# A change to a kernel

A Trainium2 kernel in Tile. Each change is traced through the code before it is run; then its result is given, and at the end why.

## The inputs

From the reference program:

~~~python
D_MODEL = 1024
BATCH = 1
SEQ = 512
DEPTH = 1
NSA_HEADS = 8
NSA_KV_GROUPS = 2
NSA_REP = NSA_HEADS // NSA_KV_GROUPS
NSA_HEAD_DIM = 64
CMP_LEN = 32
CMP_STRIDE = 16
SLC_LEN = 64
SLC_TOPK = 8
WIN_LEN = 512
Q_BLK = 128
SEL_Q_BLK = 64
FORCE_SCORE = 1.0e4
NEG = -1.0e30
GDN_HEADS = 4
GDN_HEAD_DIM = 128
GDN_CONV = 4
GDN_CHUNK = 64
FFN_DIM = 2816
FFN_CONV = 3
DEEPNORM_ALPHA = (2.0 * DEPTH) ** 0.25
DEEPNORM_BETA = (8.0 * DEPTH) ** -0.25
LN_EPS = 1e-5
RMS_EPS = 1e-6
NSA_Q_W = NSA_HEADS * NSA_HEAD_DIM
NSA_KV_W = NSA_KV_GROUPS * NSA_HEAD_DIM
GDN_W = GDN_HEADS * GDN_HEAD_DIM
IN_WIDTHS = (NSA_Q_W, NSA_KV_W, NSA_KV_W, NSA_KV_W, NSA_KV_W, NSA_KV_W, NSA_KV_W,
             3 * NSA_HEADS, 3 * GDN_W, GDN_HEADS, GDN_HEADS, GDN_W, 2 * D_MODEL)
IN_WIDTH = sum(IN_WIDTHS)
kernel_name = "nsa_gdn_gated_hybrid_deepnorm"
~~~

The reference program's inputs, by name, type and shape:

~~~text
x: float32 [1, 512, 1024]
w_in: float32 [1, 1024, 5408]
nsa_cmp_pos: float32 [1, 2, 32, 64]
nsa_cmp_w1: float32 [1, 2, 2048, 64]
nsa_cmp_w2: float32 [1, 2, 64, 64]
w_nsa_out: float32 [1, 512, 1024]
gdn_conv_w: float32 [1, 4, 1536]
gdn_a_log: float32 [1, 4]
gdn_dt_bias: float32 [1, 4]
gdn_norm_w: float32 [1, 128]
w_gdn_out: float32 [1, 512, 1024]
w_o: float32 [1, 1024, 1024]
ln1_g: float32 [1, 1024]
ln1_b: float32 [1, 1024]
ffn_w_up: float32 [1, 1024, 5632]
ffn_conv_w: float32 [1, 3, 5632]
ffn_w_down: float32 [1, 2816, 1024]
ln2_g: float32 [1, 1024]
ln2_b: float32 [1, 1024]
~~~

## The kernel

This version passes the check below. Parts that the changes do not touch are left out, as marked.

~~~python
import itertools
import math
from contextlib import ExitStack
import numpy as np
import concourse.bass as bass
import concourse.tile as tile
from concourse import mybir
from concourse._compat import with_exitstack
F32 = mybir.dt.float32
F32R = mybir.dt.float32r
AF = mybir.ActivationFunctionType
OP = mybir.AluOpType
AX = mybir.AxisListType
PSUM = bass.MemoryType.PSUM
S = 512
D = 1024
KD = 8
# ... lines 18 to 20 left out
NF = 22
NP = NF // 2
# ... lines 23 to 61 left out
def layout(a):
# ... lines 63 to 65 left out
    units = lambda w: w.reshape(w.shape[0] // 128, 128, w.shape[1] // 128, 128).transpose(2, 1, 0, 3)
    w_in = g("w_in")[0]
    widths = (512, 128, 128, 128, 128, 128, 128, 24, 1536, 4, 4, 512, 2048)
    at = np.cumsum((0,) + widths)
    col = [w_in[:, at[i]:at[i + 1]] for i in range(13)]
    q, ck, cv, sk, sv, wk, wv, ng, qkv, be, de, gg, mg = col
    tiles = []
    for h in range(4):
        for i in (1, 0, 2):
            tiles.append(qkv[:, i * 512 + h * 128:i * 512 + (h + 1) * 128])
        tiles.append(gg[:, h * 128:(h + 1) * 128])
    tiles += [ck, cv]
    for i in (slice(0, 64), slice(64, 128)):
        tiles.append(np.concatenate([sk[:, i], wk[:, i]], axis=1))
# ... lines 80 to 85 left out
    up = units(g("ffn_w_up")[0]).reshape(2, NF, 128, 8, 128).transpose(1, 2, 0, 3, 4)
    w1 = g("nsa_cmp_w1")[0].reshape(2, 16, 2, 64, 64).transpose(2, 3, 1, 0, 4).reshape(128, 16, 2, 64)
    w2 = g("nsa_cmp_w2")[0]
    pos = g("nsa_cmp_pos")[0].reshape(2, 16, 2, 64).transpose(2, 3, 0, 1).reshape(128, 2, 16)
    ch = lambda w, n: w.reshape(w.shape[0], n, 128).transpose(2, 1, 0)
    gcw = ch(g("gdn_conv_w")[0], 12).reshape(128, 3, 4, 4)
    d = {
# ... lines 93 to 98 left out
        "w2": np.concatenate([np.concatenate([w2[0], w2[0]], axis=1),
                              np.concatenate([w2[1], w2[1]], axis=1)], axis=0),
        "pos": pos,
        "tiny": np.concatenate([gcw.reshape(128, 48), np.broadcast_to(g("gdn_a_log").reshape(1, 4), (128, 4)),
                                np.broadcast_to(g("gdn_dt_bias").reshape(1, 4), (128, 4)),
                                g("gdn_norm_w")[0].reshape(128, 1)], axis=1),
        "wm": wm.reshape(8, 128, 8, 128),
        "wo": g("w_o")[0].reshape(4, 2, 128, 2, 512).transpose(1, 2, 3, 0, 4),
        "up": up,
        "fcw": ch(g("ffn_conv_w")[0], 44),
        "down": g("ffn_w_down")[0].reshape(NF // 2, 2, 128, 2, 512).transpose(3, 0, 2, 1, 4),
        "lnr": np.stack([g("ln1_g")[0], g("ln1_b")[0], g("ln2_g")[0], g("ln2_b")[0]]),
    }
    return {k: np.ascontiguousarray(v) for k, v in d.items()}
LAG = 1
PRE = 150
LATE = 2500
SHIFT = {'q0': -145, 'a0': -3160, 'b0': -2897, 'a1': -1567, 'b1': -1214, 'a2': -669, 'q3': -440, 'j3': -2154, 'a4': -1760, 'g2': 2211, 'o2': -4563, 'i1': -138, 'b5': -1422, 'y2': 402, 'q1': -8014, 'g1': -1551, 'y3': 8737, 'y1': 59, 'b3': -1705, 'k0': 2, 'm2': -8060, 'g3': 1693, 'b6': 0, 'v2': -39, 'j1': -105, 'm0': -4343, 'b7': -399, 'o3': 198, 'y0': 69, 'q2': 1367, 'g4': -13060, 'm3': -869, 'v0': 51, 'j0': -3953, 'v1': 20, 'o1': -5670, 'v3': 718, 'o0': -2311, 'n2': -8069, 'g0': -2749, 'b2': 104, 'k1': -1999, 'j2': 125, 'p0': 153, 'a3': -126, 'm1': -2337, 'n3': -71, 'n1': -1122, 'i0': -1387, 'a5': -724, 'p1': -116, 'i2': -116, 'i3': 286, 'n0': -13, 'a6': -114, 'g5': 541, 'b4': 688, 'a7': 1553, 'w2': 6, 'w3': 139, 'w1': -1280, 'w0': 197, 'c': -18}
# ... lines 117 to 123 stand in the diff
    nc = tc.nc
    V, A, G, PE = nc.vector, nc.scalar, nc.gpsimd, nc.tensor
    def E(name, h, d="V"):
        return {"V": V, "G": G, "A": A}[ENGINE.get(f"{name}{h}", d)]
    def bc(ap, shape):
        return ap.to_broadcast(shape)
    class Rows:
        def __init__(self, st, name, bufs, **kw):
            self.small = st.enter_context(tc.tile_pool(name=name + "_s", bufs=bufs, **kw))
            st.callback(self.fill)
            self.big = st.enter_context(tc.tile_pool(name=name, bufs=bufs, **kw))
            self.bufs, self.used = bufs, {}
        def tile(self, shape, dt, name, tag=None, bufs=None):
            kw = {"name": name}
            if tag is not None:
                kw["tag"] = tag
            if bufs is not None:
                kw["bufs"] = bufs
            n = 4 * math.prod(shape[1:])
            if n % 256 == 0:
                return self.big.tile(list(shape), dt, **kw)
            n, m = -(-n // 32) * 32, bufs or self.bufs
            self.used[tag or name] = max(n * m, self.used.get(tag or name, 0))
            return self.small.tile(list(shape), dt, **kw)
        def fill(self):
            left = -sum(self.used.values()) % 256
            if left:
                self.small.tile([128, left // 4], F32, name="rest")
    psum = lambda name, bufs: ctx.enter_context(tc.tile_pool(name=name, bufs=bufs, space=PSUM))
    for side, n in (("left", 128), ("right", 224)):
        edge = ctx.enter_context(tc.tile_pool(name="edge_" + side, bufs=1, side=side))
        edge.tile([128, n // 4], F32, name="edge_" + side)
    cp = Rows(ctx, "consts", 1)
    wp = ctx.enter_context(tc.tile_pool(name="stream", bufs=2))
    early = ExitStack()
    pool = lambda st, **kw: st.enter_context(tc.tile_pool(**kw))
    xp = pool(early, name="xp", bufs=1, side="left")
    ph1 = ExitStack()
    nsa = Rows(ph1, "nsa", 1, side="right")
    sp = Rows(ph1, "slots", 1, side="right")
    def slot(tag, name, shape=(128, 512), dt=F32):
        return sp.tile(list(shape), dt, name=name, tag=tag, bufs=BUFS[tag])
    ps1 = ExitStack()
    pg = ps1.enter_context(tc.tile_pool(name="pg", bufs=BUFS["pg"], space=PSUM))
    ps0 = ExitStack()
    pb = ps0.enter_context(tc.tile_pool(name="pb", bufs=1, space=PSUM))
    gps = lambda shape=(128, 512): pg.tile(list(shape), F32, name="gps")
    dps = lambda shape=(128, 512): pd.tile(list(shape), F32, name="dps")
    aps = lambda shape=(128, 512): pa.tile(list(shape), F32, name="aps")
    xh = xp.tile([128, KD, S], F32R, name="xh")
    xl = xp.tile([128, KD, S], F32R, name="xl")
    ess = ExitStack()
    es = pool(ess, name="es", bufs=1, side="left")
    def load_all():
        xr = [es.tile([128, S], F32, name=f"xr{k}") for k in range(KD)]
        raw = [es.tile([128, 2, 288], F32, name=f"wB{k}") for k in range(KD // 2)]
        for k in range(KD):
            n = 2 if k < 2 else 1
            for i in range(n):
                ts = slice(i * S // n, (i + 1) * S // n)
                nc.sync.dma_start(out=xr[k][:, ts], in_=d["xT"][:, k, ts])
                if i == 0 and k < 2:
                    nc.sync.dma_start(out=raw[0][:, k], in_=d["wB"][:, k, :])
                elif i == 0 and k % 2 == 0:
                    nc.sync.dma_start(out=raw[k // 2], in_=d["wB"][:, k:k + 2, :])
        return xr, [r[:, i] for r in raw for i in range(2)]
    def split_block(k, xr, raw):
        wh = wp.tile([128, 288], F32R, name="wh", bufs=BUFS["wh"])
        wl = wp.tile([128, 288], F32R, name="wl", bufs=BUFS["wl"])
        n = 2 if k < 2 else 1
        for i in range(n):
            ts = slice(i * S // n, (i + 1) * S // n)
            A.activation(xh[:, k, ts], xr[:, ts], AF.Copy)
            if i == 0:
                if k == 0:
                    V.tensor_copy(wh, raw)
                else:
                    A.activation(wh, raw, AF.Copy)
                V.tensor_tensor(wl, raw, wh.bitcast(F32), op=OP.subtract)
            V.tensor_tensor(xl[:, k, ts], xr[:, ts], xh[:, k, ts].bitcast(F32), op=OP.subtract)
        return wh, wl
    def split_w(src, shape, eng, first=A):
        raw = wp.tile(shape, F32, name="raw", bufs=BUFS["raw"])
        nc.sync.dma_start(out=raw, in_=src)
        half = shape[1] // 2
        hi, lo = [], []
        for i in range(2):
            r = raw[:, i * half:(i + 1) * half]
            wh = wp.tile([128, half] + list(shape[2:]), F32R, name="wh", bufs=BUFS["wh"])
            if first is A:
                A.activation(wh, r, AF.Copy)
            else:
                first.tensor_copy(wh, r)
            wl = wp.tile([128, half] + list(shape[2:]), F32R, name="wl", bufs=BUFS["wl"])
            eng.tensor_tensor(wl, r, wh.bitcast(F32), op=OP.subtract)
            hi += [wh[:, k] for k in range(half)]
            lo += [wl[:, k] for k in range(half)]
        return hi, lo
    def product(ps, w, m, n):
        (wh, wl), (mh_, ml_) = w, m
        first = None
        for k in range(n):
            i = PE.matmul(ps, wh[k], mh_(k), start=(k == 0), stop=False)
            first = first or i
            PE.matmul(ps, wh[k], ml_(k), start=False, stop=False)
            PE.matmul(ps, wl[k], mh_(k), start=False, stop=(k == n - 1))
        return first
    HOLD = {}
    dr = ctx.enter_context(tc.tile_pool(name="sums", bufs=1, space=bass.MemoryType.DRAM))
    wsum = [dr.tile([128, NP, S], F32, name=f"wsum{i}") for i in range(4)]
    osum = [dr.tile([128, TT, S], F32, name=f"osum{i}") for i in range(4)]
    FIRST = {}
    def sums_o():
        o = d["wo"]
        todo = [(0, o[0, :, 0], 0), (1, o[0, :, 1], 0), (0, o[0, :, 1], 1), (1, o[1, :, 1], 1), (2, osum[1], 0), (2, o[0, :, 0], 1),
# ... lines 239 to 244 stand in the diff
        return d["down"][c, :, :, r, :].rearrange("j p c -> p j c")
    def sums(n, after):
        todo = [[(0, w_block(0, 0), 0), (1, w_block(0, 1), 0)], [(0, w_block(0, 1), 1)], [(1, w_block(1, 1), 1)],
                [(2, wsum[1], 0)], [(2, w_block(0, 0), 1)], [(3, wsum[2], 0)], [(3, w_block(1, 0), 1)]][n]
        for to, src, add in todo:
            i = G.dma_start(out=wsum[to], in_=src, **({"accum_op": OP.add} if add else {}))
            tc.add_manual_dep(i.ins, after.ins.name, mybir.DependencyInfo(
                mybir.DependencyClass.NoSync, mybir.DependencyReason.SCHED_ONLY), reason="its predecessor has landed")
    def gemm_t(u, eng=None, after=None):
        w = split_w(d["wT"][u], [128, KD, 128], E("ws", u, "G"), E("wh", u, "A"))
        ps = gps()
        FIRST[u] = first = product(ps, w, (lambda k: xh[:, k, :], lambda k: xl[:, k, :]), KD)
        if after is not None:
            tc.add_manual_dep(first.ins, after.ins.name, mybir.DependencyInfo(
                mybir.DependencyClass.NoSync, mybir.DependencyReason.SCHED_ONLY), reason="its rows have no room before")
        return ps
    def rsqrt(o, i, n):
        G.tensor_tensor(o, i, minus_half[:, :n], op=OP.pow)
# ... lines 263 to 265 left out
    def token_major():
        pss = [pb.tile([128, 288], F32, name=f"pb{t}") for t in range(TT)]
        xr, raw = load_all()
        for k in range(KD):
            wh, wl = split_block(k, xr[k], raw[k])
            for t in range(TT):
                ts = slice(t * 128, (t + 1) * 128)
                PE.matmul(pss[t], xh[:, k, ts], wh, start=(k == 0), stop=False)
                PE.matmul(pss[t], xh[:, k, ts], wl, start=False, stop=False)
                PE.matmul(pss[t], xl[:, k, ts], wh, start=False, stop=(k == KD - 1))
        for t in range(TT):
            ps = pss[t]
            hi = vcat[:, t, :, :, 0, :]
            src = ps[:, :256].rearrange("p (a b c) -> p a b c", a=2, b=2)
            A.activation(hi, src, AF.Copy)
            V.tensor_tensor(vcat[:, t, :, :, 1, :], src, hi.bitcast(F32), op=OP.subtract)
            A.activation(gsig[:, t, :], ps[:, 256:280], AF.Tanh, scale=0.5)
            A.activation(bd[:, t, :], ps[:, 280:288], AF.Copy)
        V.tensor_scalar(gsig, gsig, 0.5, 0.5, op0=OP.mult, op1=OP.add)
# ... lines 285 to 288 left out
    for i in range(8):
        PE.matmul(idle[:, :128], still, still, start=True, stop=True)
    token_major()
    ps0.close()
    ess.close()
# ... lines 294 to 296 left out
    fcw = cp.tile([128, 2 * NF, 3], F32, name="fcw")
# ... lines 298 to 306 left out
    with tc.high_priority(offset=-PRE):
        V.tensor_copy(upper_r, C["upper"])
        G.tensor_copy(same_r, C["same"])
        V.tensor_scalar(gnw, gnw, 0.5, None, op0=OP.mult)
    minus_half = cp.tile([128, 8], F32, name="minus_half")
    V.memset(minus_half, -0.5)
    with tc.high_priority(offset=-LATE):
        nc.sync.dma_start(out=fcw, in_=d["fcw"])
        V.tensor_scalar(fcw[:, NF:, :], fcw[:, NF:, :], 0.5, None, op0=OP.mult)
# ... lines 316 to 322 left out
    def decays():
        sm = lambda name: nsa.tile([128, TT, GH], F32, name=name)
        tb = sm("tb")
        A.activation(tb, bd[:, :, 0:4], AF.Tanh, scale=0.5)
        V.tensor_scalar(hbeta, tb, 0.25, 0.25, op0=OP.mult, op1=OP.add)
        V.tensor_scalar(beta, tb, 0.5, 0.5, op0=OP.mult, op1=OP.add)
# ... lines 329 to 333 left out
        A.activation(e, ay, AF.Exp, scale=-1.0)
        z = sm("sz")
        V.tensor_scalar(z, e, 2.0, None, op0=OP.add)
        V.reciprocal(z, z)
        V.tensor_tensor(z, z, e, op=OP.mult)
        z2 = sm("sz2")
        V.tensor_tensor(z2, z, z, op=OP.mult)
        acc = sm("sacc")
# ... lines 342 to 345 left out
        V.tensor_tensor(acc, acc, z, op=OP.mult)
        V.scalar_tensor_tensor(acc, y, 0.0, acc, op0=OP.max, op1=OP.add)
# ... lines 348 to 351 left out
        V.tensor_tensor(gdl, gdec, gdh.bitcast(F32), op=OP.subtract)
        ps = dps()
# ... lines 354 to 360 left out
    def conv_silu(ps, w, o, key, h):
        acc = slot("in", "acc")
        A.activation(acc, ps, AF.Copy, scale=w[:, 3:4])
# ... lines 364 to 373 left out
        A.activation(th, acc, AF.Tanh, scale=0.5)
# ... lines 375 to 430 left out
    def gdn_mid(h):
# ... lines 432 to 439 left out
        PE.matmul(pe, upper_r, grh, start=True, stop=False)
        PE.matmul(pe, upper_r, grl, start=False, stop=True)
# ... lines 442 to 450 left out
        at = st["at"] = slot("st", "at", c4)
        for c2 in range(2):
# ... lines 453 to 456 left out
            cs = slice(c2 * 2, c2 * 2 + 2)
# ... lines 458 to 461 left out
    def gdn_tri(h):
        st = HS[h]
        m = st["m"]
        lo = slot("mid", "lo", c4)
        E("lo", h).tensor_tensor(lo, m, bc(C["low"][:, None, :], c4), op=OP.mult)
# ... lines 467 to 471 left out
        for r0, n in ((8, 16), (0, 8)):
            rs = slice(r0, r0 + 8)
            sh = (128, TT, 8, n)
            pl = dps(sh)
# ... lines 476 to 481 left out
        xs = sp.tile([128, TT, 16], F32, name="xs", bufs=2)
        E("xs", h).tensor_copy(xs, bc(C["row"][:, None, :], (128, TT, 16)))
# ... lines 484 to 491 left out
    def gdn_inv(h):
        st = HS[h]
        m, z = st["m"], st["z"]
        px = dps(c4)
# ... lines 496 to 498 left out
        half = lambda t: t.rearrange("p c (b two j) -> p c b two j", two=2, j=16)[:, :, :, 1, :]
        py = dps((128, TT, 64))
# ... lines 501 to 504 left out
        pz = dps((128, TT, 64))
# ... lines 506 to 510 left out
        px = dps(c4)
# ... lines 512 to 515 left out
        py = dps((128, TT, 32))
# ... lines 517 to 520 left out
        A.activation(ym[f2[0]], py[f2[0]], AF.Copy, scale=-1.0)
        V.tensor_scalar(ym[f2[1]], py[f2[1]], -1.0, None, op0=OP.mult)
        pz = dps((128, TT, 32))
# ... lines 524 to 528 left out
        px = dps((64, TT, 64))
# ... lines 530 to 534 left out
        py = dps((64, TT, 64))
# ... lines 536 to 538 left out
        A.activation(ym, py, AF.Copy, scale=-1.0)
        pz = dps((64, TT, 64))
# ... lines 541 to 543 left out
    def gdn_out(h):
        st = HS[h]
        kq, kd, vb, at, z, gk = (st[k] for k in ("kq", "kd", "vb", "at", "z", "gk"))
# ... lines 547 to 581 left out
    def gdn_gate(h):
# ... lines 583 to 586 left out
        A.activation(gt, pgt, AF.Tanh, scale=0.5)
        gs = slot("out", "gs")
        V.scalar_tensor_tensor(gs, gt, 1.0, pgt, op0=OP.add, op1=OP.mult)
# ... lines 590 to 596 left out
        V.tensor_tensor(t, cq, cq, op=OP.mult)
        V.scalar_tensor_tensor(t, t, 1.0 / 128, so[:, 0], op0=OP.mult, op1=OP.mult)
        V.tensor_scalar(t, t, RMS_EPS, None, op0=OP.add)
        rsqrt(t, t, TT)
        V.tensor_tensor(t, t, cq, op=OP.mult)
        y = slot("out", "y", c4)
        rowscale(E("y", h), y, ot, so[:, 2, :, None])
        py = dps(c4)
# ... lines 605 to 609 left out
        ps = gemm_t(18 + g, after=HOLD.get("k") if g else None)
# ... lines 611 to 622 left out
        ps = gemm_t(20 + pr, after=HOLD.get(2 * pr - 3))
# ... lines 624 to 636 left out
    def compressed():
# ... lines 638 to 640 left out
        w2 = ct.tile([128, 128], F32, name="w2")
# ... lines 642 to 654 left out
        for i in range(2):
            w1.append(wp.tile([128, 8, 128], F32, name="raw", bufs=BUFS["raw"]))
            nc.sync.dma_start(out=w1[i], in_=d["w1"][:, 8 * i:8 * i + 8].rearrange("p a b c -> p a (b c)"))
        ph = aps()
# ... lines 659 to 668 left out
        V.tensor_tensor(t, u, u, op=OP.mult)
        V.tensor_scalar(t, t, 0.044715, 1.0, op0=OP.mult, op1=OP.add)
        V.tensor_tensor(t, t, u, op=OP.mult)
        A.activation(t, t, AF.Tanh, scale=GELU_C)
        V.scalar_tensor_tensor(u, t, 1.0, u, op0=OP.add, op1=OP.mult)
# ... lines 674 to 693 left out
    def cmp_attn(g):
        sh = (128, TT, 4, 32)
        ps = aps(sh)
# ... lines 697 to 704 left out
        V.tensor_reduce(mx, s, axis=AX.X, op=OP.max)
# ... lines 706 to 709 left out
        V.tensor_reduce(sm, s, axis=AX.X, op=OP.add)
# ... lines 711 to 716 left out
        hi = nsa.tile([128, S], F32R, name="pch")
        lo = nsa.tile([128, S], F32R, name="pcl")
        pf = pt.rearrange("p a b -> p (a b)")
        A.activation(hi, pf, AF.Copy)
        V.tensor_tensor(lo, pf, hi.bitcast(F32), op=OP.subtract)
# ... lines 722 to 726 left out
    UNITS = [((0, 0), (1, 0)), ((0, 1), (1, 1)), ((0, 2),), ((0, 3),), ((1, 2),), ((1, 3),)]
    POUT = {}
    def scores(h, u):
        g = h // 4
        slope = 2.0 ** -(h + 1)
        parts = UNITS[u]
        w = 512 // len(parts)
        ps = aps((128, len(parts), w))
# ... lines 735 to 738 left out
        brs, ts = slice(br, br + len(parts)), slice(t * 128, n)
        PE.matmul(ps[:, :, :n], Q2[h][:, ts], KK[g][0][:, brs, :n], start=True, stop=False)
        HOLD["k"] = HOLD[h] = PE.matmul(ps[:, :, :n], Q2[h][:, ts], KK[g][1][:, brs, :n], start=False, stop=True)
        for i, (br, t) in enumerate(parts):
            n = (t + 1) * 128
            V.tensor_tensor_reduce(out=s[:, i, :n], in0=ps[:, i, :n], in1=C["alibi"][:, 512 - n:], scale=-slope,
                                   scalar=3.0e38, op0=OP.add, op1=OP.min, accum_out=mn[:, 0, i:i + 1])
            A.activation(s[:, i, :n], s[:, i, :n], AF.Exp, scale=-1.0, bias=mn[:, 0, i:i + 1],
                         accum_out=mn[:, 1, i:i + 1])
        V.reciprocal(mn[:, 2, :], mn[:, 1, :])
        for i, (br, t) in enumerate(parts):
            n = (t + 1) * 128
            e = E(f"p{u}", h)
            sc = gsig[:, t, (br + 1) * 8 + h:(br + 1) * 8 + h + 1]
            if e is A:
                V.tensor_tensor(mn[:, 2, i:i + 1], mn[:, 2, i:i + 1], sc, op=OP.mult)
                A.activation(s[:, i, :n], s[:, i, :n], AF.Copy, scale=mn[:, 2, i:i + 1])
# ... lines 756 to 758 left out
    def flip(h, u, s):
        g = h // 4
        if h % 4 == 0 and u == 0:
            for j in range(4):
                rs = slice(32 * j, 32 * j + 32)
                G.tensor_copy(vm[rs, j], vcb[rs, g].rearrange("p a b -> p (a b)").bitcast(F32))
        parts = UNITS[u]
        br, t = parts[0]
        n = t + 1
        pt = aps((128, len(parts), n, 128))
        for i in range(len(parts)):
            for k in range(n):
                PE.transpose(pt[:, i, k, :], s[:, i, k * 128:(k + 1) * 128], ident)
        own = (slice(br, br + len(parts)), slice(t, 4 * t + 1, 3))
        th, tl = pth[:, own[0], own[1], :], ptl[:, own[0], own[1], :]
        A.activation(th, pt, AF.Copy)
        V.tensor_tensor(tl, pt, th.bitcast(F32), op=OP.subtract)
# ... lines 776 to 780 left out
        for k in range(4):
            c = min(k, 2)
            w = vcat[:, k, br, g].rearrange("p a b -> p (a b)")
            for i, src in enumerate((pth, ptl)):
                PE.matmul(pout[:, 128 * c:], w, src[:, br, 3 * k + c:3 * k + 4, :],
# ... lines 786 to 789 left out
        for i in range(2):
            PE.matmul(pout, vm[:, j], PC[g][i], start=False, stop=(i == 1))
# ... lines 792 to 799 left out
    def attn(h, us):
        for u in us:
# ... lines 802 to 804 left out
            late.append((h, u, s))
# ... lines 806 to 809 left out
    def merge(i, pl):
        ps = gemm_t(24 + i)
        t = pl.tile([128, S], F32, name="mt", bufs=BUFS["mg" if pl is mgp else "mr"])
        A.activation(t, ps, AF.Tanh, scale=0.5)
        MG[i] = t
    pd = ps1.enter_context(tc.tile_pool(name="pd", bufs=BUFS["pd"], space=PSUM))
    pa = ps1.enter_context(tc.tile_pool(name="pa", bufs=BUFS["pa"], space=PSUM))
    po = ps1.enter_context(tc.tile_pool(name="po", bufs=1, space=PSUM))
    decays()
    yo = mgp = None
    at = 0
    for step in ORDER:
        f = {"c": compressed, "k": keys, "q": queries, "p": cmp_attn, "a": lambda h: attn(h, (0, 1, 2)), "b": lambda h: attn(h, (3, 4, 5)),
             "i": gdn_k, "j": gdn_q, "v": gdn_v, "m": gdn_mid, "n": gdn_tri, "w": gdn_inv, "y": gdn_gate,
             "o": gdn_out, "g": lambda i: merge(i, mgp)}[step[0]]
        with tc.high_priority(offset=-(at + SHIFT.get(step, 0))):
            p0 = tc.tile_snap_priority()
            f(*[int(i) for i in step[1:]])
            at += tc.tile_snap_priority() - p0
        if step == "c":
# ... lines 830 to 835 stand in the diff
    ps1.close()
    mix = ExitStack()
    mx = pool(mix, name="mx", bufs=1, side="right")
    mh = mx.tile([128, KD, S], F32R, name="mh")
    ml = mx.tile([128, KD, S], F32R, name="ml")
    wos = ExitStack()
    wop = pool(wos, name="wop", bufs=1, side="right")
    mid = ExitStack()
    mg2 = pool(mid, name="mg2", bufs=1, side="right")
    yoh = mg2.tile([128, 2 * GH, S], F32R, name="yoh")
    ps2 = ExitStack()
    pm = ps2.enter_context(tc.tile_pool(name="pm", bufs=2, space=PSUM))
    pg = ps2.enter_context(tc.tile_pool(name="pg2", bufs=2, space=PSUM))
    gps = lambda shape=(128, 512): pg.tile(list(shape), F32, name="gps")
    ah = wop.tile([128, 3, TT, 256], F32R, name="ah")
    al = wop.tile([128, 3, TT, 256], F32R, name="al")
    ob = []
    def o_load():
        n = len(ob)
        src = [d["wo"][0, :, 0], d["wo"][1, :, 0], osum[0], osum[2], d["wo"][1, :, 1], osum[1], osum[3]][n // 2]
        raw = wp.tile([128, 2, S], F32, name="raw", bufs=BUFS["raw"])
        nc.sync.dma_start(out=raw, in_=src[:, n % 2 * 2:n % 2 * 2 + 2, :])
        hi = wop.tile([128, 2, S], F32R, name="woh", bufs=BUFS["wo"])
        lo = wop.tile([128, 2, S], F32R, name="wol", bufs=BUFS["wo"])
        A.activation(hi, raw, AF.Copy)
        V.tensor_tensor(lo, raw, hi.bitcast(F32), op=OP.subtract)
        ob.append((hi, lo))
    def split(hi, lo, x):
        A.activation(hi, x, AF.Copy)
        V.tensor_tensor(lo, x, hi.bitcast(F32), op=OP.subtract)
    yol = []
    for i in range(8):
        src = (oT + yT)[i]
        A.activation(yoh[:, i, :], src, AF.Copy)
        yol.append(yo_tile("yol", F32R))
        V.tensor_tensor(yol[i], src, yoh[:, i, :].bitcast(F32), op=OP.subtract)
    done = BUFS["mg"]
    for m in range(8):
        while done < min(16, max(2 * m + 4, BUFS["mg"] + 2)):
            merge(done, mg2)
            done += 1
        wh, wl = split_w(d["wm"][m], [128, KD, 128], V)
        t = []
        for b in range(2):
            ps = pm.tile([128, S], F32, name=f"pm{b}")
            product(ps, (wh[4 * b:], wl[4 * b:]), (lambda k: yoh[:, 4 * b + k, :], lambda k: yol[4 * b + k]), 4)
            v = MG.pop(2 * m + b)
            V.scalar_tensor_tensor(v, v, 1.0, ps, op0=OP.add, op1=OP.mult)
            t.append(v)
        V.tensor_tensor(t[0], t[0], t[1], op=OP.add)
        j = m // 2
        if m % 2 == 0:
            even = t[0]
            split(mh[:, m, :256], ml[:, m, :256], even[:, :256])
            s = wop.tile([128, 256], F32, name="as", bufs=2)
            V.tensor_tensor(s, even[:, :256], even[:, 256:], op=OP.subtract)
            split(mh[:, m, 256:], ml[:, m, 256:], s)
        else:
            odd = t[0]
            split(mh[:, m, :], ml[:, m, :], odd)
            s0, s1, s3 = even[:, 256:], even[:, :256], odd[:, :256]
            V.tensor_tensor(s0, s0, odd[:, 256:], op=OP.subtract)
            split(ah[:, 0, j], al[:, 0, j], s0)
            V.tensor_tensor(s1, s0, s1, op=OP.subtract)
# ... lines 900 to 902 left out
        if 1 <= m <= BUFS["wo"]:
            o_load()
    mid.close()
    early.close()
    ps2.close()
    ln = Rows(ctx, "ln", 1, side="left")
    x1 = ln.tile([128, TT, D], F32, name="x1")
    wxs = ExitStack()
    wx = pool(wxs, name="wx", bufs=1, side="left")
# ... lines 912 to 917 left out
    def layer_norm(r, gb, st, after=lambda i: None, halves=(0, 1)):
# ... lines 919 to 926 left out
        for i in halves:
            cs = slice(i * 512, (i + 1) * 512)
# ... lines 929 to 935 left out
    def x1_parts(t, i):
        ts = slice(t * 128, (t + 1) * 128)
        pt = pt3.tile([128, 4, 128], F32, name="pt")
        for j in range(4):
            PE.transpose(pt[:, j, :], x1[:, t, (4 * i + j) * 128:(4 * i + j + 1) * 128], ident)
        hi, lo = mh[:, 4 * i:4 * i + 4, ts], ml[:, 4 * i:4 * i + 4, ts]
        A.activation(hi, pt, AF.Copy)
        V.tensor_tensor(lo, pt, hi.bitcast(F32), op=OP.subtract)
# ... lines 944 to 946 left out
    for t in range(TT):
        nc.sync.dma_start(out=x1[:, t, :], in_=d["x"][t * 128:(t + 1) * 128, :])
        A.activation(x1[:, t, :], x1[:, t, :], AF.Copy, scale=ALPHA)
    st1 = [ln.tile([128, 2, 6], F32, name=f"sa{t}") for t in range(TT)]
    def o_product(a, ps, fresh, n):
        for j in range(TT):
# ... lines 953 to 955 left out
            for t in range(2):
                ts = slice(t * 128, t * 128 + 128)
                for i, (x, y) in enumerate(((0, 0), (0, 1), (1, 0))):
                    PE.matmul(ps[t], a[x](j)[:, ts], w[y][:, j % 2, :], start=fresh and j == 0 and i == 0,
                              stop=j == TT - 1 and i == 2, skip_group_check=True)
    def o_add(t, i, ps, f, done=False):
        r = x1[:, t, i * 512:(i + 1) * 512]
        V.scalar_tensor_tensor(r, ps, f, r, op0=OP.mult, op1=OP.add)
        if done:
            V.bn_stats(out=st1[t][:, i, :], in_=r)
    def pure_o(m, cs):
        return (lambda j: mh[:, 2 * j + m, cs]), (lambda j: ml[:, 2 * j + m, cs])
    def sum_o(s):
        return (lambda j: ah[:, s, j]), (lambda j: al[:, s, j])
    lo_, hi_ = slice(0, 256), slice(256, 512)
# ... lines 971 to 998 left out
    wos.close()
    NE = 2
    fws = ExitStack()
    fw = pool(fws, name="fw", bufs=1, side="left")
    first = {}
    for p in range(NE):
        for b in range(2):
            raw = wp.tile([128, KD, 128], F32, name="raw", bufs=BUFS["raw"])
            nc.sync.dma_start(out=raw, in_=d["up"][p, :, b])
            wh = fw.tile([128, KD, 128], F32R, name=f"wh{p}{b}")
            wl = fw.tile([128, KD, 128], F32R, name=f"wl{p}{b}")
            A.activation(wh, raw, AF.Copy)
            V.tensor_tensor(wl, raw, wh.bitcast(F32), op=OP.subtract)
            first[p, b] = (wh, wl, pu.tile([128, S], F32, name=f"pu{b}"))
    for half in range(2):
        hs = slice(half * 256, half * 256 + 256)
        for n, (wh, wl, ps) in enumerate(first.values()):
            if half == 0 and n == 2:
                x1_both(2)
            if half == 0 and n == 3:
                x1_both(3)
            product(ps[:, hs], ([wh[:, k] for k in range(KD)], [wl[:, k] for k in range(KD)]),
                    (lambda k: mh[:, k, hs], lambda k: ml[:, k, hs]), KD)
    fws.close()
# ... lines 1023 to 1034 stand in the diff
        raw = wp.tile([128, 2, S], F32, name="raw", bufs=BUFS["raw"])
        nc.sync.dma_start(out=raw[:, :len(js)], in_=src[:, js[0]:js[0] + len(js), :])
        r = []
        for i, j in enumerate(js):
# ... lines 1039 to 1046 stand in the diff
            A.activation(hi, raw[:, i], AF.Copy)
# ... lines 1048 to 1074 stand in the diff
        G.tensor_tensor(th, th, g[1], op=OP.mult)
# ... lines 1076 to 1092 stand in the diff
    ln2 = tw.tile([128, 2, D], F32, name="ln2")
    rows_of(ln2, 2)
# ... lines 1095 to 1118 stand in the diff
    GROUPS = [[0]] + [[j, j + 1] for j in range(1, NP, 2)]
    def go(a, src, ps, fresh, ahead=None, then=None):
        for g, js in enumerate(GROUPS):
            if ahead is not None and 1 <= g <= 3:
                sum_parts(ahead, g - 1, last)
            if then is not None and 1 <= g <= 4:
                then(g - 1)
            ws = soon.pop() if soon else block(src, js)
            pairs = [(j, w, t) for j, w in zip(js, ws) for t in range(2)]
            if then is not None and g == len(GROUPS) - 1:
                pairs.sort(key=lambda x: x[2])
            for j, w, t in pairs:
                last = three(ps[t], a, j, t, w, fresh and j == 0, j == NP - 1)
    def take(t, cs, ps, op):
        r = x1[:, t, cs]
        V.scalar_tensor_tensor(r, r, ALPHA, ps, op0=OP.mult, op1=op)
    def more(t, cs, ps, op):
        r = x1[:, t, cs]
        V.tensor_tensor(r, r, ps, op=op)
    stats = [ln.tile([128, 2, 6], F32, name=f"st{t}") for t in range(TT)]
    def count(t, i):
        V.bn_stats(out=stats[t][:, i, :], in_=x1[:, t, i * 512:(i + 1) * 512])
    def norm(t, halves=(0, 1)):
        ts = slice(t * 128, (t + 1) * 128)
        r = x1[:, t, :]
        layer_norm(r, ln2, stats[t], lambda j: nc.sync.dma_start(
            out=out[ts, j * 512:(j + 1) * 512], in_=r[:, j * 512:(j + 1) * 512]), halves)
# ... lines 1146 to 1148 left out
    px, pz = bank("px"), bank("pz")
    go(pure(0), b11, px, True)
    for t in range(2):
        take(t, left, px[t], OP.add)
    py = [pu.tile([128, S], F32, name=f"pu{t}") for t in range(2)]
    go(pure(1), b21, py, True, ahead=0)
    for t in range(2):
        more(t, left, py[t], OP.add)
        count(t, 0)
    go(summed(0), wsum[0], pz, True, ahead=1)
    for t in range(2):
        take(2 + t, right, pz[t], OP.add)
    go(summed(1), wsum[2], px, False, ahead=3)
    for t in range(2):
        take(t, right, px[t], OP.subtract)
    go(summed(3), b22, pz, False, ahead=2)
    for t in range(2):
        more(t, right, pz[t], OP.add)
        count(t, 1)
    go(summed(2), wsum[1], px, False, then=half_norm)
    for t in range(2):
        more(2 + t, right, px[t], OP.subtract)
# ... lines 1171 to 1181 stand in the diff
        held += zip((j, j + 1), block(wsum[3], [j, j + 1], hold))
    for t in range(2):
        for j, w in held:
            three(px[t], a, j, t, w, False, j == NP - 1)
        take(2 + t, left, px[t], OP.add)
        count(2 + t, 0)
        norm(2 + t)
_INS = ["consts", "xT", "x", "wT", "wB", "w1", "w2", "pos", "tiny", "wm", "wo", "up",
        "fcw", "down", "lnr"]
def program(arrays):
    import concourse.bacc as bacc
    nc = bacc.Bacc("TRN2", target_bir_lowering=False, num_devices=1, dynamic_dma_scratch_size=4096)
    d = {k: nc.dram_tensor(f"in_{k}", arrays[k].shape, F32, kind="ExternalInput").ap() for k in _INS}
    out = nc.dram_tensor("out_0_dram", (S, D), F32, kind="ExternalOutput").ap()
# ... lines 1196 to 1204 left out
~~~

## The check

Each version is built for the chip and then run in the instruction-level simulator with its race detector on. The run must end, and the outputs must be finite and agree with the reference within bounds. A version can fail by a data race, a semaphore race, a deadlock, NaN or inf, wrong values, a read of memory that it has not written, or a refusal by the build. The simulator fills memory that was never written with NaN and refuses most reads of bytes that still belong to an earlier tile. Tile gives a tile its slot at its first write; tiles of one tag take their slots in the order in which the code first writes them, while other ready work may be reordered; a deadlock over slots is found when the kernel is built. The race detector takes semaphore waits and drains, with what follows from them, as order. Queue order serves between TensorE's matmuls and transposes, except in the row-tile case below; on another engine it does not order a compute instruction's write after an earlier compute instruction's read, whatever the distance. It also counts as data races, when nothing orders them, two engines on one PSUM bank and 32-partition quadrant, reads included; two matmuls from different row tiles of one tiling mode into one bank and quadrant; and two Pool instructions in which different Q7 cores both read or both write the same 16 partitions, the cores being counted from each operand's start partition. A wait on an engine's compute instruction covers its earlier compute instructions. Most reads of SBUF or PSUM bytes last written under another tensor's name are refused, padding included.

## Change 1, to the kernel above

~~~diff
--- before.py
+++ after.py
@@ -117,7 +117,11 @@
 ENGINE = {'p36': 'V', 'p15': 'V', 'p44': 'A', 'p52': 'A', 'vb0': 'A', 'p03': 'A', 'p24': 'G', 'p14': 'A', 'p40': 'V', 'kd2': 'A', 'p45': 'A', 'kd0': 'V', 'p26': 'V', 'vb1': 'A', 'lo3': 'G', 'p04': 'A', 'p05': 'V', 'p54': 'G', 'p56': 'A', 'kd1': 'A', 'kd3': 'A', 'sq1': 'V', 'xs3': 'G', 'vb2': 'A', 'wh31': 'V', 'ws4': 'V', 'ws11': 'V', 'ws29': 'V', 'p23': 'V', 'wh2': 'A', 'wh43': 'V', 'p57': 'A', 'ws43': 'V', 'wh42': 'V', 'ws30': 'V', 'wh8': 'V', 'ws14': 'G', 'wh32': 'G', 'wh35': 'G', 'ws15': 'V', 'sq3': 'V', 'y1': 'V', 'z3': 'V', 'wh0': 'A', 'wh36': 'G', 'wh38': 'G', 'wh1': 'G', 'ws1': 'V', 'ws18': 'V', 'ws38': 'G', 'p46': 'V', 'wh39': 'V', 'sv2': 'V', 'sk0': 'G', 'p53': 'V', 'ws16': 'V', 'ws36': 'V', 'ws40': 'V', 'ws5': 'V', 'p07': 'A', 'xs2': 'G', 'ck2': 'V', 'wh34': 'G', 'ws21': 'G', 'wh46': 'G', 'ws42': 'V', 'wh47': 'G', 'ws32': 'G', 'wh44': 'A', 'ws34': 'G', 'ws39': 'V', 'lo0': 'G', 'gx80': 'V', 'gx81': 'G', 'gx82': 'G', 'gx83': 'V', 'xs1': 'V', 'ws27': 'G', 'sv0': 'G', 'ws0': 'V', 'wh5': 'V', 'wh22': 'G', 'ws9': 'V', 'wh6': 'A', 'wh17': 'A', 'cv1': 'V', 'wh37': 'V', 'ws25': 'G', 'ws17': 'V', 'ws20': 'V', 'wh14': 'V', 'wh30': 'A', 'cv2': 'G', 'wh33': 'G', 'ws28': 'V', 'cv21': 'V', 'ws35': 'V', 'wh24': 'V', 'ck0': 'G', 'y2': 'A', 'p06': 'A', 'ck1': 'G', 'ck30': 'G', 'p27': 'A', 'p16': 'A', 'y3': 'G', 'z2': 'G', 'ws13': 'G', 'ws12': 'V', 'ws31': 'V', 'p17': 'A', 'gx160': 'G', 'wh13': 'G', 'p37': 'G', 'wh4': 'V', 'ws19': 'V', 'sk3': 'G', 'wh21': 'G', 'wh28': 'A', 'wh15': 'A', 'ws37': 'G', 'p42': 'A', 'ws33': 'G', 'wh16': 'A', 'ws24': 'V', 'ck31': 'V', 'vb3': 'V', 'xs0': 'V', 'wh3': 'A', 'ws10': 'V', 'wh12': 'A', 'ws23': 'V', 'p25': 'A', 'wh11': 'V', 'ws26': 'V', 'wh25': 'A', 'wh26': 'V', 'cq32': 'V', 'p43': 'A', 'cv11': 'V', 'wh23': 'A', 'p13': 'G', 'wh10': 'A', 'wh18': 'V', 'wh7': 'A', 'wh20': 'V', 'cq31': 'V', 'cq22': 'G', 'p10': 'A', 'p35': 'A', 'p12': 'A', 'p11': 'V', 'wh19': 'V', 'p41': 'G', 'lo2': 'V', 'cv12': 'V', 'ck10': 'V', 'cq0': 'V', 'p20': 'A', 'wh9': 'A', 'p00': 'V', 'ck32': 'V', 'p34': 'V', 'ws45': 'G', 'sk2': 'V', 'ws8': 'V', 'cv31': 'V', 'ck20': 'V', 'ck12': 'V', 'sq0': 'V', 'ws46': 'V', 'p51': 'A', 'cv10': 'V', 'wh41': 'V', 'p47': 'G', 'ws3': 'G', 'cq30': 'V', 'p50': 'V', 'gx163': 'V', 'p21': 'G', 'ck21': 'V', 'gx161': 'V', 'wh40': 'A', 'z1': 'V', 'cv20': 'V', 'sv1': 'V', 'gy161': 'V', 'lo1': 'G', 'cq21': 'G', 'gy162': 'V', 'ws22': 'G', 'gy160': 'G', 'ws41': 'V', 'ws7': 'G', 'gy82': 'V', 'cv22': 'V', 'wh45': 'V', 'sk1': 'V', 'cq10': 'G', 'ws6': 'G', 'p32': 'V', 'p30': 'V', 'wh29': 'V', 'gy80': 'G', 'z0': 'G', 'sq2': 'V', 'wh27': 'G', 'ws47': 'G', 'sv3': 'V', 'cv0': 'G', 'p01': 'V', 'cv32': 'V', 'cq11': 'V', 'cq1': 'V', 'gy83': 'V', 'p22': 'V', 'gy81': 'V', 'p33': 'V', 'ws2': 'G', 'ck22': 'V', 'cq20': 'V', 'y0': 'V', 'ws44': 'V'}
 ORDER = "q0 k0 i0 q1 j0 c m0 n0 w0 i1 j1 v0 p0 v1 o0 a0 y0 b0 a1 m1 b1 a2 n1 w1 b2 i2 j2 o1 y1 m2 n2 a3 v2 w2 q2 o2 q3 y2 g0 b3 k1 p1 i3 j3 m3 g1 a4 n3 b4 a5 g2 v3 w3 g3 b5 a6 b6 g4 a7 o3 b7 y3 g5".split()
 SUMS = [4, 5, 2, 3, 8, 9, 10, 22]
-ROUNDS = [2, 4, 6, 8, 10, 13, 15]
+SUMS_U = [23, 11, 24, 12, 13, 25, 14, 27]
+U_AT = [1, 2, 0, 3]
+SEVEN = [5, 7, 9, 11, 13, 15, 17]
+NA = 9
+ROUNDS = [2, 4, 6, 8, 10, 12, 14]
 BUFS = {"wo": 5, "w2": 2, 'in': 3, 'st': 6, 'mid': 3, 'out': 5, 'att': 3, 'ob': 1, 'qf': 2, 'kq': 2, 'lx': 1, 'pg': 2, 'pd': 2, 'pa': 3, 'raw': 3, 'wh': 3, 'wl': 3, 'q2': 4, 'mg': 6, 'mr': 3}
 @with_exitstack
 def body(ctx: ExitStack, tc: tile.TileContext, d, out):
@@ -239,6 +243,18 @@
                 (3, osum[2], 0), (3, o[1, :, 0], 1)]
         for (to, src, add), u in zip(todo, SUMS):
             i = G.dma_start(out=osum[to], in_=src, **({"accum_op": OP.add} if add else {}))
+            tc.add_manual_dep(i.ins, FIRST[u].ins.name, mybir.DependencyInfo(
+                mybir.DependencyClass.NoSync, mybir.DependencyReason.SCHED_ONLY), reason="its predecessor has landed")
+    usum = dr.tile([128, len(SEVEN), 4, 4 * 128], F32, name="usum")
+    def u_block(r, c):
+        a, n = SEVEN[0], len(SEVEN)
+        return d["up"][a:a + 2 * n:2, :, c, 4 * r:4 * r + 4, :].rearrange("u p k f -> p u (k f)")
+    def sums_u():
+        at = lambda i: usum[:, :, U_AT[i], :]
+        todo = [(0, u_block(0, 0), 0), (1, u_block(0, 1), 0), (0, u_block(0, 1), 1), (1, u_block(1, 1), 1),
+                (2, at(1), 0), (2, u_block(0, 0), 1), (3, at(2), 0), (3, u_block(1, 0), 1)]
+        for (to, src, add), u in zip(todo, SUMS_U):
+            i = G.dma_start(out=at(to), in_=src, **({"accum_op": OP.add} if add else {}))
             tc.add_manual_dep(i.ins, FIRST[u].ins.name, mybir.DependencyInfo(
                 mybir.DependencyClass.NoSync, mybir.DependencyReason.SCHED_ONLY), reason="its predecessor has landed")
     def w_block(r, c):
@@ -830,6 +846,7 @@
             yo = pool(early, name="yo", bufs=1, side="left")
             mgp = pool(early, name="mg", bufs=1, side="left")
     sums_o()
+    sums_u()
     tail = ExitStack()
     tail.enter_context(tc.high_priority(offset=-100000))
     ph1.close()
@@ -1023,12 +1040,58 @@
     wxs.close()
     ps3.close()
     fp = ctx.enter_context(tc.tile_pool(name="ffn", bufs=1, side="left"))
-    ph = fp.tile([128, 3, NP, 256], F32R, name="ph")
-    pl = fp.tile([128, 3, NP, 256], F32R, name="pl")
-    sr = [fp.tile([128, NP, 256], F32, name=f"sr{i}", tag=f"sr{i}") for i in range(4)]
+    class Parts:
+        def __init__(self, name, shape, dt, src=(), **kw):
+            self.name, self.shape, self.dt, self.kw = name, shape, dt, kw
+            self.t = [self.part(src[0], "a", NA)]
+            if len(src) > 1:
+                self.rest(src[1])
+        def rest(self, pool_):
+            self.t.append(self.part(pool_, "b", NP - NA))
+        def part(self, pool_, x, n):
+            kw = {"bufs": self.kw["bufs"]} if "bufs" in self.kw else {}
+            return pool_.tile([128] + self.shape + [n, 256], self.dt, name=self.name + x,
+                              tag=self.kw.get("tag", self.name) + x, **kw)
+        def js(self, a, b, i=None):
+            t, o = (self.t[0], 0) if b <= NA else (self.t[1], NA)
+            return t[:, a - o:b - o] if i is None else t[:, i, a - o:b - o]
+        def j(self, j, i=None):
+            r = self.js(j, j + 1, i)
+            return r[:, 0] if not isinstance(i, slice) else r[:, :, 0]
+    ph = Parts("ph", [3], F32R, (fp,))
+    pl = Parts("pl", [3], F32R, (fp,))
+    sr = [Parts(f"sr{i}", [], F32, (fp,)) for i in range(4)]
     fss = ExitStack()
     fs = pool(fss, name="fs", bufs=1, side="right")
     pdn = psum("pdn", 1)
+    sxs = ExitStack()
+    sx = pool(sxs, name="sx", bufs=1, side="left")
+    xs_ = [tuple(sx.tile([128, 4, 256], F32R, name=f"s{x}{i}") for x in "hl") for i in range(4)]
+    def x_sum(i, terms, last=None):
+        raw = wp.tile([128, 4, 256], F32, name="raw", bufs=BUFS["raw"])
+        n = 0
+        for f, (k, cs) in terms:
+            for y in (mh, ml):
+                src = y[:, 4 * k:4 * k + 4, cs].bitcast(F32)
+                e = E(f"xs{i}", n)
+                if last is None and n == 0:
+                    first_ = src
+                elif last is None and n == 1:
+                    e.tensor_tensor(raw, first_, src, op=OP.add)
+                else:
+                    a = raw if n > (0 if last is not None else 1) else last
+                    e.tensor_tensor(raw, a, src, op=OP.add if f > 0 else OP.subtract)
+                n += 1
+        hi, lo = xs_[i]
+        A.activation(hi, raw, AF.Copy)
+        E("xl", i).tensor_tensor(lo, raw, hi.bitcast(F32), op=OP.subtract)
+        return raw
+    x11, x12, x21, x22 = ((k, slice(256 * r, 256 * r + 256)) for r in range(2) for k in range(2))
+    def x_sums():
+        s = x_sum(0, [(1, x21), (-1, x22)])
+        s = x_sum(1, [(-1, x11)], s)
+        x_sum(3, [(1, x12)], s)
+        x_sum(2, [(1, x11), (-1, x21)])
     soon = []
     turn = itertools.cycle(range(5))
     def block(src, js, hold=None):
@@ -1039,8 +1102,8 @@
             if hold is not None:
                 hi, lo = hold(j)
             elif next(turn) > 2:
-                hi = fp.tile([128, S], F32R, name="wh2", bufs=BUFS["w2"])
-                lo = fp.tile([128, S], F32R, name="wl2", bufs=BUFS["w2"])
+                hi = fq.tile([128, S], F32R, name="wh2", bufs=BUFS["w2"])
+                lo = fq.tile([128, S], F32R, name="wl2", bufs=BUFS["w2"])
             else:
                 hi = wp.tile([128, 1, S], F32R, name="wh", bufs=BUFS["wh"])[:, 0]
                 lo = wp.tile([128, 1, S], F32R, name="wl", bufs=BUFS["wl"])[:, 0]
@@ -1048,27 +1111,124 @@
             V.tensor_tensor(lo, raw[:, i], hi.bitcast(F32), op=OP.subtract)
             r.append((hi, lo))
         return r
+    def seven(p):
+        n = SEVEN.index(p)
+        px = pdn.tile([128, S], F32, name=f"px{n % 2}")
+        py = pdn.tile([128, S], F32, name="pz0")
+        pz = pdn.tile([128, S], F32, name="pz1")
+        f = [fs.tile([128, S], F32, name=f"wf{b}", bufs=1) for b in range(2)]
+        left_, right_ = slice(0, 256), slice(256, 512)
+        raws, cut = {}, {}
+        def weights(i):
+            if i % 2 == 0:
+                raws[i] = raw = wp.tile([128, 2, 512], F32, name="raw", bufs=BUFS["raw"])
+                flat = lambda c, a, b: d["up"][p, :, c, a:b, :].rearrange("p (a k) f -> p a (k f)", k=4)
+                if i == 0:
+                    nc.sync.dma_start(out=raw, in_=flat(0, 0, 8))
+                elif i == 2:
+                    nc.sync.dma_start(out=raw, in_=usum[:, n, 0:2, :])
+                elif i == 4:
+                    nc.sync.dma_start(out=raw[:, 0:1], in_=usum[:, n, 2:3, :])
+                    nc.sync.dma_start(out=raw[:, 1:2], in_=flat(1, 4, 8))
+                else:
+                    nc.sync.dma_start(out=raw[:, 0:1], in_=usum[:, n, 3:4, :])
+            r = raws[i - i % 2][:, i % 2]
+            hi = wp.tile([128, 512], F32R, name="wh", bufs=BUFS["wh"])
+            lo = wp.tile([128, 512], F32R, name="wl", bufs=BUFS["wl"])
+            E("uh", 10 * p + i, "A").activation(hi, r, AF.Copy)
+            E("ul", 10 * p + i).tensor_tensor(lo, r, hi.bitcast(F32), op=OP.subtract)
+            return hi, lo
+        def mul(i, ps, a, fresh):
+            hi, lo = weights(i)
+            m = None
+            for k in range(4):
+                ks = slice(128 * k, 128 * k + 128)
+                for w, x in ((hi, a[0]), (hi, a[1]), (lo, a[0])):
+                    q = PE.matmul(ps[:, :256], w[:, ks], x(k), start=fresh and k == 0 and m in (None, q0),
+                                  stop=k == 3 and w is lo) if False else PE.matmul(
+                        ps[:, :256], w[:, ks], x(k), start=fresh and m is None, stop=k == 3 and w is lo,
+                        skip_group_check=True)
+                    m = m or q
+            return m
+        pure_ = lambda v: tuple((lambda k, y=y: y[:, 4 * v[0] + k, v[1]]) for y in (mh, ml))
+        sum_ = lambda i: tuple((lambda k, y=y: y[:, k]) for y in xs_[i])
+        mul(0, px, pure_(x11), True)
+        A.activation(f[0][:, left_], px[:, :256], AF.Copy)
+        yield
+        mul(1, py, pure_(x12), True)
+        V.tensor_tensor(f[0][:, left_], f[0][:, left_], py[:, :256], op=OP.add)
+        mul(2, px, sum_(1), False)
+        A.activation(f[1][:, left_], px[:, :256], AF.Copy, scale=-1.0)
+        yield
+        mul(3, pz, sum_(0), True)
+        A.activation(f[1][:, right_], pz[:, :256], AF.Copy)
+        mul(4, px, sum_(2), False)
+        V.tensor_tensor(f[1][:, right_], f[1][:, right_], px[:, :256], op=OP.subtract)
+        yield
+        mul(5, pz, sum_(3), False)
+        V.tensor_tensor(f[1][:, left_], f[1][:, left_], pz[:, :256], op=OP.add)
+        mul(6, px, pure_(x22), False)
+        A.activation(f[0][:, right_], px[:, :256], AF.Copy)
+        yield f
+    def gated(p, b, ps):
+        w = fcw[:, b * NF + p, :]
+        acc = fs.tile([128, S], F32, name=f"fa{b}", bufs=2)
+        A.activation(acc, ps, AF.Copy, scale=w[:, 2:3])
+        for i in (1, 0):
+            n = 2 - i
+            V.scalar_tensor_tensor(acc[:, n:], ps[:, :S - n], w[:, i:i + 1], acc[:, n:],
+                                   op0=OP.mult, op1=OP.add)
+        return acc
+    raws_ = {}
+    def plain(p, b, half, ps):
+        if half == 0:
+            raws_[b] = wp.tile([128, KD, 128], F32, name="raw", bufs=BUFS["raw"])
+            nc.sync.dma_start(out=raws_[b], in_=d["up"][p, :, b])
+        r = raws_[b][:, 4 * half:4 * half + 4]
+        hi = wp.tile([128, 4, 128], F32R, name="wh", bufs=BUFS["wh"])
+        lo = wp.tile([128, 4, 128], F32R, name="wl", bufs=BUFS["wl"])
+        A.activation(hi, r, AF.Copy)
+        V.tensor_tensor(lo, r, hi.bitcast(F32), op=OP.subtract)
+        m = None
+        for j in range(4):
+            k = 4 * half + j
+            for i, (w, x) in enumerate(((hi, mh), (hi, ml), (lo, mh))):
+                q = PE.matmul(ps, w[:, j], x[:, k, :], start=k == 0 and i == 0, stop=k == KD - 1 and i == 2,
+                              skip_group_check=True)
+                m = m or q
+        return m if half == 0 else None
+    ahead = None
     for p in range(NF):
+        if p == SEVEN[-1] + 1:
+            sxs.close()
+            fq = ctx.enter_context(tc.tile_pool(name="ffn2", bufs=1, side="left"))
+            for x in [ph, pl] + sr:
+                x.rest(fq)
+        if p == NE:
+            x_sums()
         g = []
+        if p in SEVEN:
+            f = next(ahead)
+            g = [gated(p, b, f[b]) for b in range(2)]
+        elif p + 1 in SEVEN:
+            ahead = seven(p + 1)
         for b in range(2):
+            if p in SEVEN:
+                continue
             if p < NE:
                 ps = first[p, b][2]
             else:
-                wu = split_w(d["up"][p, :, b], [128, KD, 128], V)
                 ps = pu.tile([128, S], F32, name=f"pu{b}")
-                i = product(ps, wu, (lambda k: mh[:, k, :], lambda k: ml[:, k, :]), KD)
+                i = None
+                for half in range(2):
+                    if p + 1 in SEVEN and (b or half):
+                        next(ahead)
+                    i = plain(p, b, half, ps) or i
                 if b == 0 and p in ROUNDS:
                     sums(ROUNDS.index(p), i)
             if b == 1 and p == NF - 1:
                 soon.append(block(w_block(0, 0), [0]))
-            w = fcw[:, b * NF + p, :]
-            acc = fs.tile([128, S], F32, name=f"fa{b}", bufs=2)
-            A.activation(acc, ps, AF.Copy, scale=w[:, 2:3])
-            for i in (1, 0):
-                n = 2 - i
-                V.scalar_tensor_tensor(acc[:, n:], ps[:, :S - n], w[:, i:i + 1], acc[:, n:],
-                                       op0=OP.mult, op1=OP.add)
-            g.append(acc)
+            g.append(gated(p, b, ps))
         th = fs.tile([128, S], F32, name="fth", bufs=3)
         A.activation(th, g[0], AF.Tanh, scale=0.5)
         V.scalar_tensor_tensor(th, th, 1.0, g[0], op0=OP.add, op1=OP.mult)
@@ -1076,17 +1236,18 @@
         j = p // 2
         t1, t2 = th[:, :256], th[:, 256:]
         if p % 2 == 0:
-            A.activation(ph[:, 0, j], t1, AF.Copy)
-            V.tensor_tensor(pl[:, 0, j], t1, ph[:, 0, j].bitcast(F32), op=OP.subtract)
-            V.tensor_tensor(sr[2][:, j], t1, t2, op=OP.subtract)
+            A.activation(ph.j(j, 0), t1, AF.Copy)
+            V.tensor_tensor(pl.j(j, 0), t1, ph.j(j, 0).bitcast(F32), op=OP.subtract)
+            V.tensor_tensor(sr[2].j(j), t1, t2, op=OP.subtract)
             a11, a21 = t1, t2
         else:
             both = th.rearrange("p (a c) -> p a c", a=2)
-            A.activation(ph[:, 1:3, j], both, AF.Copy)
-            V.tensor_tensor(pl[:, 1:3, j], both, ph[:, 1:3, j].bitcast(F32), op=OP.subtract)
-            V.tensor_tensor(sr[0][:, j], a21, t2, op=OP.subtract)
-            V.tensor_tensor(sr[1][:, j], sr[0][:, j], a11, op=OP.subtract)
-            V.tensor_tensor(sr[3][:, j], sr[1][:, j], t1, op=OP.add)
+            bs = slice(1, 3)
+            A.activation(ph.j(j, bs), both, AF.Copy)
+            V.tensor_tensor(pl.j(j, bs), both, ph.j(j, bs).bitcast(F32), op=OP.subtract)
+            V.tensor_tensor(sr[0].j(j), a21, t2, op=OP.subtract)
+            V.tensor_tensor(sr[1].j(j), sr[0].j(j), a11, op=OP.subtract)
+            V.tensor_tensor(sr[3].j(j), sr[1].j(j), t1, op=OP.add)
     fss.close()
     mix.close()
     tw = ctx.enter_context(tc.tile_pool(name="tw", bufs=1, side="right"))
@@ -1095,24 +1256,24 @@
     parts, TAG = {}, {0: "sl", 1: "sr0", 3: "sr1", 2: "sr3"}
     def sum_parts(s, n, after):
         if n == 0:
-            lo = (fp if parts else tw).tile([128, NP, 256], F32R, name=f"sl{s}", tag=TAG[s])
-            parts[s] = tw.tile([128, NP, 256], F32R, name="hs", tag="hs", bufs=2), lo
-        js = slice(4 * n, min(4 * n + 4, NP))
-        hi, lo = (x[:, js] for x in parts[s])
-        for i in (A.activation(hi, sr[s][:, js], AF.Copy),
-                  V.tensor_tensor(lo, sr[s][:, js], hi.bitcast(F32), op=OP.subtract)):
+            parts[s] = (Parts(f"hs{s}", [], F32R, (tw, tw), tag="hs", bufs=2),
+                        Parts(f"sl{s}", [], F32R, (fp, fq) if parts else (tw, tw), tag=TAG[s]))
+        js = ((0, 5), (5, NA), (NA, NP))[n]
+        hi, lo = (x.js(*js) for x in parts[s])
+        for i in (A.activation(hi, sr[s].js(*js), AF.Copy),
+                  V.tensor_tensor(lo, sr[s].js(*js), hi.bitcast(F32), op=OP.subtract)):
             tc.add_manual_dep(i.ins, after.ins.name, mybir.DependencyInfo(
                 mybir.DependencyClass.NoSync, mybir.DependencyReason.SCHED_ONLY), reason="weight blocks go first")
     def three(ps, a, j, t, w, first, last):
         ts = slice(t * 128, t * 128 + 128)
         for i, (x, y) in enumerate(((0, 0), (0, 1), (1, 0))):
-            m = PE.matmul(ps, a[x][:, j, ts], w[y], start=first and i == 0, stop=last and i == 2,
+            m = PE.matmul(ps, a[x](j)[:, ts], w[y], start=first and i == 0, stop=last and i == 2,
                           skip_group_check=True)
         return m
     def pure(i):
-        return ph[:, i], pl[:, i]
+        return tuple((lambda j, x=x: x.j(j, i)) for x in (ph, pl))
     def summed(s):
-        return parts[s]
+        return tuple(x.j for x in parts[s])
     def bank(tag):
         return [pdn.tile([128, S], F32, name=f"{tag}{t}") for t in range(2)]
     left, right = slice(0, 512), slice(512, 1024)
@@ -1171,11 +1332,13 @@
     for t in range(2):
         count(2 + t, 1)
     NL = 10
-    big = [pl_.tile([128, 5, S], F32R, name=f"w4{i}", tag=t, **kw) for i, (pl_, t, kw) in enumerate(
-        ((tw, "sl", {}), (fp, "sr0", {}), (tw, "hs", {"bufs": 2}), (tw, "hs", {"bufs": 2})))]
+    big = [(tw if i != 1 else fq).tile([128, 4 if i % 2 == 2 else 5, S], F32R, name=f"w4{i}") for i in range(4)] if False else [
+        tw.tile([128, 4, S], F32R, name="w40", tag="sla"), fp.tile([128, 4, S], F32R, name="w41", tag="sr0a"),
+        tw.tile([128, 4, S], F32R, name="w42", tag="hsa", bufs=2), tw.tile([128, 4, S], F32R, name="w43", tag="hsa", bufs=2),
+        fq.tile([128, 2, S], F32R, name="w44"), fq.tile([128, 2, S], F32R, name="w45")]
     def hold(j):
         i = j - (NP - NL)
-        return big[2 * (i // 5)][:, i % 5], big[2 * (i // 5) + 1][:, i % 5]
+        return big[2 * (i // 4)][:, i % 4], big[2 * (i // 4) + 1][:, i % 4]
     a = pure(2)
     held = [(0, block(wsum[3], [0])[0])]
     for j in range(1, NP, 2):
~~~

### Trace

1. Hunks in order.
 - Constants: `SUMS_U`, `U_AT`, `SEVEN`, `NA = 9`; `ROUNDS` is now all even.
 - `usum`: a DRAM tile [128, 7, 4, 512] filled by eight Pool DMAs in `sums_u`, called after `sums_o`.
 - `Parts` splits `ph`, `pl`, `sr` into 9 slices in `fp` and 2 in the later pool `fq`.
 - New left pool `sx` (eight 4096-byte tiles) and `x_sums`.
 - `block` takes `wh2`/`wl2` from `fq`.
 - `seven` computes odd units by seven half products in banks `px0/px1`, `pz0`, `pz1`; `gated` and `plain` replace inline code.
 - `sum_parts`, `three`, `pure`, `summed`, `big` and `hold` are adapted to the parts.

2. `usum` contents. Let A, B, C, D be blocks (r,c) = (0,0), (0,1), (1,0), (1,1) of `up`. `todo` gives at(0)=A+B, at(1)=B+D, at(2)=A+B+D, at(3)=A+B+C+D. `U_AT = [1,2,0,3]` stores them at positions 1, 2, 0, 3. `d["up"][5:19:2]` picks 5, 7, ..., 17, seven units, matching `len(SEVEN)`. Source and target are both [128, 7, 512].

3. Are the accumulating DMAs ordered? The Trainium skill's DMA page says that an accumulate beside another access of the same bytes loses writes, and that only the completion semaphore orders them. The manual edges are NoSync and give no such order. However, `usum` is a Tile tile, and the write, the accumulate and `in_=at(1)` all go through tracked accesses, so Tile puts waits on those pairs. The later `nc.sync` loads of `usum[:, n, ...]` overlap the same tile and get waits too. That closes the race.

4. Do the edges in `SUMS_U` exist and run forward? Units 23, 11, 24, 12, 13, 25, 14, 27 belong to q3, head 2's gate y2, g0, head 3's three gemms, g1 and g3. `ORDER` has q3, y2, g0, i3, j3, g1, v3, g3, consistent with that order. All come before `sums_u()`, so `FIRST[u]` is filled. No cycle follows, since those matmuls read nothing from `usum`.

5. Algebra of `seven`. The unpacking gives x11=(k0,r0), x12=(k1,r0), x21=(k0,r1), x22=(k1,r1). `x_sums` gives s0=x21-x22, s1=s0-x11, s3=s1+x12, s2=x11-x21.
 - Weights: i=0 A, 1 C, 2 A+B+D, 3 A+B, 4 B+D, 5 D, 6 A+B+C+D.
 - f0 left = A·x11 + C·x12, right.
 - f1 right = (A+B)s0 - [A·x11+(A+B+D)s1+(B+D)s2]: the A terms vanish, B leaves x21, D leaves x22. Right.
 - f1 left = -[A·x11+(A+B+D)s1] + (A+B)s0 + D·s3 = B·x11 + D·x12. Right.
 - f0 right adds (A+B+C+D)x22 to px and leaves A·x21 + C·x22. Right.

6. `x_sum` by hand. With `last` None, n=0 stores `first_`, n=1 adds mh+ml of x21 into `raw`, n=2 and n=3 subtract x22's two parts. With `last` given, n=0 reads `last` and n=1 reads `raw`. Every byte of `raw` is written before it is read. Four `raw` tiles pass through three slots; the first one's last readers precede the fourth's first write.

7. PSUM accumulation. `mul` sets start only on the first matmul of a fresh product. px takes products 0, 2, 4, 6, with start only at 0; pz takes 3 and 5; py takes 1. The PSUM page says first_mm clears the bits of the whole bank; no other group opens in px between product 0 and 6, and `plain` uses the `pu` banks. Mid-group reads by ScalarE and VectorE are followed by further matmuls, and Tile serialises same-bank pairs. The `q0` expression sits in the untaken arm of `if False`, so it is never evaluated. `pdn` still has four tags, the names that `bank` uses.

8. Generator counts. For p=4 the `next` calls fall before (b0,h1), (b1,h0), (b1,h1): three. p=5 calls the fourth, which yields `f`. Likewise p=10/11 and p=16/17. `gated` then reads `wf0`/`wf1`, whose both halves are written. The next pair's `wf` writes are emitted only after those reads.

9. Could `raw` with 3 slots deadlock? Order for one pair: R0 plain b0, R1 weights 0/1, R2 weights 2/3, R3 plain b1, R4 weights 4/5, R5 weight 6. R3 needs R0, finished in (b0,h1); R4 needs R1, finished at weights(1), before it; R5 needs R2, read by weights(3) in the third step. No tile waits on a later one. R5 has only half 0 written, and only `[:, 0]` is read.

10. `sums` in even rounds: p=2, 4, ..., 14 are never in `SEVEN`. `plain` returns the first matmul for half 0 and None for half 1, so `i` holds a matmul. Good.

11. `Parts`. j=8 gives b=9, part a; j=9 (p=18) gives part b at index 0. At p=18 `sx` closes after p=17's final `next` was traced, then `fq` opens above `fp`, and `rest` adds the b tiles. `block` first runs at p=21, when `fq` exists. The `js` ranges (0,5), (5,9), (9,11) never straddle. With a slice `i`, `[:, :, 0]` leaves [128, 2, 256], the shape of `both`.

12. Tail tags: `sl1` uses sr0a/sr0b, `sl3` sr1, `sl2` sr3, each after `sr` of that tag was consumed. `hold` maps i=0..3, 4..7, 8..9 to `big` pairs with 4, 4, 2 slices, so ten blocks fit. Tiles of 8192 bytes fit the 9216-byte tags.

13. Space at p>=18. Left: `fp` 92160, `fq` 12288+8192+8192+8192=36864, x1 16384. Right: mh/ml 32768, `fs` 8192+6144+4096=18432. Stream 24576, edges 352. Sum 221536 bytes. With a 4096-byte scratch out of 229376, about 225100 remain, so about 3600 are left for `consts` and the small `ln` rows. For p<18 the sum is 4096 lower. The lines that place the constant tables (`C`, the identity) are left out; fcw and small rows need under 1.5 KiB, but a 2048-byte alibi table kept there could tip it. The total cannot be formed.

14. Weighing. The printed logic closes everywhere: values, banks, slots, names. The riskiest access is the load of `usum` after chained accumulates, closed by Tile's tracking of the DRAM tile. The remaining risk is step 13, a refusal for space, which the printed lines do not establish. The forecast is a pass, with refusal by the build as the main alternative.

Verdict before the run: it passes the check (chance of passing: 70 in 100).

### Result

The version passed the check.

## Why change 1 passed

A near version produced NaN or inf:

~~~text
NonfiniteError: wsum3_103 has 65536 nan elements, 100%
~~~

From that version to this one:

~~~diff
--- before.py
+++ after.py
@@ -122,5 +122,5 @@
 SEVEN = [5, 7, 9, 11, 13, 15, 17]
 NA = 9
-ROUNDS = [2, 4, 6, 8, 10, 13, 15]
+ROUNDS = [2, 4, 6, 8, 10, 12, 14]
 BUFS = {"wo": 5, "w2": 2, 'in': 3, 'st': 6, 'mid': 3, 'out': 5, 'att': 3, 'ob': 1, 'qf': 2, 'kq': 2, 'lx': 1, 'pg': 2, 'pd': 2, 'pa': 3, 'raw': 3, 'wh': 3, 'wl': 3, 'q2': 4, 'mg': 6, 'mr': 3}
 @with_exitstack
~~~

The easiest place to break was the call `sums(ROUNDS.index(p), i)`. The new loop runs `if p in SEVEN: continue` before it, so a round placed on p = 5, 7, ..., 17 is dropped without any error. `ROUNDS = [2, 4, 6, 8, 10, 12, 14]` shares no number with `SEVEN`. All seven rounds are therefore issued, each with a matmul from `plain` as its `after`.

The near version had 13 and 15 in the last two places, both in `SEVEN`. Entries 5 and 6 of `todo`, `(3, wsum[2], 0)` and `(3, w_block(1, 0), 1)`, are the only writers of `wsum[3]`, and they were never emitted. The message names `wsum3` with 65536 NaN elements, 100%. The likely read is `block(wsum[3], [0])`, which loads 128 × 1 × 512 = 65536 elements. The deciding rule comes from the check: DRAM never written reads as NaN. In the kernel before the change 13 and 15 were safe, because no `continue` skipped odd units.

The seven products recombine correctly. `usum` is a tracked tile, so its copy, accumulates and loads are ordered by waits. The Trainium skill's DMA page requires such waits around an accumulating DMA.

On a chip. No chip run of this version is shown, and a pass in the simulator leaves that open.

The trace in hindsight. The forecast was right. Step 10 decided it: it checked every round against `SEVEN` and found a matmul in `i`, which is exactly what the near version lacks. It did not say that a skipped round leaves `wsum[3]` unwritten. Recounted: the block algebra, three `next` calls plus one, the three `raw` slots, the 9216-byte tags, and 221536 bytes with about 3600 left. Step 13 left its total open because the constant tables are left out; its 4096-byte scratch follows `dynamic_dma_scratch_size=4096` in `program`. The pass settles that the space sufficed. Step 4 relied partly on left-out `gemm_t` calls of the heads.

To carry over. When some iterations of a loop gain an early `continue`, check every side job scheduled by iteration number in that loop, and confirm that each buffer read later still has its writer emitted.
